# A change to a kernel

A Trainium2 kernel in raw Bass. Each change is traced through the code before it is run; then its result is given, and at the end why.

## The inputs

From the reference program:

~~~python
D_MODEL = 1024
BATCH = 1
SEQ = 256
DEPTH = 1
CHUNK = 64
EXPAND = 2
E_A = EXPAND * D_MODEL // 2
E_B = EXPAND * D_MODEL // 2
A_GROUPS = 8
A_BLOCK = 128
B_GROUPS = 8
CONV_WIDTH = 31
PLE_DIM = 256
NORM_EPS = 1e-6
LN_EPS = 1e-5
N_IN = 3 * E_A + 3 * E_B + 2 * D_MODEL
SPLIT_IDX = [E_A, 2 * E_A, 3 * E_A, 3 * E_A + E_B, 3 * E_A + 2 * E_B,
             3 * E_A + 3 * E_B, 3 * E_A + 3 * E_B + D_MODEL]
HEAD_DIM = 64
N_HEADS_A = 8
N_HEADS_B = 8
D_A = N_HEADS_A * HEAD_DIM
D_B = N_HEADS_B * HEAD_DIM
N_IDX_HEADS = 8
IDX_DIM = 64
D_RNN = 512
N_RNN_BLOCKS = 8
RNN_BLOCK = D_RNN // N_RNN_BLOCKS
CONV_WIDTH_2 = 4
LRU_C = 8.0
D_FF = 4 * D_MODEL
MOBA_BLOCK = 256
MOBA_TOPK = 3
DSA_MAX_TOPK = 256
Q_BLOCK = 128
N_BUCKETS = 32
MAX_DISTANCE = 128
N_BRANCHES = 3
N_ATTN_HEADS = N_HEADS_A + N_HEADS_B
EPS = 1e-6
NEG = -1e30
D_IN = sum(IN_SPLITS)
IN_OFFSETS = tuple(int(o) for o in np.cumsum(IN_SPLITS)[:-1])
_drawn_inputs = setup_inputs
def setup_inputs(seed=0):
    out = dict(first_inputs(seed))
    for name, value in second_inputs(seed + 1).items():
        if name != "x":
            out[name + "_2"] = value
    return out
def setup_inputs(seed=0):
    import zlib
    import numpy as np
    out = dict(_drawn_inputs(seed))
    spreads = {}
    factors = {'b_in': 3.315,
     'a_ln_g': 3.936,
     'a_ln_b': 6.404,
     'b_conv_b': 4.24,
     'b_gn_g': 3.392,
     'b_gn_b': 6.577,
     'ple_norm_g': 9.977,
     'b_r_2': 8.0,
     'b_i_2': 7.289,
     'a_bs': 2.895}
    for name, (base, spread) in spreads.items():
        noise = np.random.default_rng([zlib.crc32(name.encode()), seed]).standard_normal(out[name].shape)
        drawn = base * np.exp(spread * noise) if base else spread * noise
        out[name] = __import__('jax').numpy.asarray(drawn.astype(out[name].dtype))
    for name, factor in factors.items():
        out[name] = (out[name] * factor).astype(out[name].dtype)
    return out
~~~

## The kernel

This version passes the check below. Parts that the changes do not touch are left out, as marked.

~~~python
import numpy as np
import concourse.bass as bass
from concourse import mybir
from contextlib import ExitStack
F32 = mybir.dt.float32
F32R = mybir.dt.float32r
ALU = mybir.AluOpType
ACT = mybir.ActivationFunctionType
P = 128
S = 256
D = 1024
KD = D // P
# ... lines 13 to 19 left out
NT = 4
# ... lines 21 to 23 left out
NEG = -1e30
TAKEN = -3e38
EPS = 1e-6
LN_EPS = 1e-5
IDX_SCALE = (HEADS ** -0.5) * (DH ** -0.5)
UW = 2048
SLOTS = 3
LRU_C = 8.0
C_BIN, C_NORM, C_CONVB, C_GNG, C_GNB, C_PLE, C_FIN, C_MIX = 0, 64, 72, 80, 88, 96, 104, 112
D_MLP, D_CW2, D_CB2, D_BR, D_BI, D_LAM, D_LNG, D_LNB = 0, 8, 24, 28, 32, 36, 40, 48
def plan_units():
# ... lines 35 to 37 left out
    for kind, n in (("v", 4), ("u", 4), ("za", 4), ("zb", 4), ("ga", 4), ("gb", 4), ("pa", 4), ("pb", 4),
                    ("ple", 1), ("out", 4), ("ple2", 1), ("gate", 4), ("qi", 2), ("ki", 1), ("xc", 2),
                    ("yc", 2), ("kb", 2), ("qb", 2), ("vb", 2), ("qa", 2), ("ka", 2), ("va", 2),
                    ("g2", 12), ("pc2", 2), ("pb2", 2), ("pa2", 2), ("wo", 4), ("up", 1)):
# ... lines 42 to 46 left out
FIRST = {}
for _c, (_kind, _j) in enumerate(UNITS):
    if _j == 0:
        FIRST[_kind] = _c
ACT_DRAINS = ("ab", "ag", "v", "u", "za", "zb", "ga", "gb", "up")
DVE_DRAINS = ("pa", "pb", "out", "gate", "qi", "ki", "xc", "yc", "kb", "qb", "vb", "qa", "ka", "va", "g2",
              "pc2", "pb2", "pa2", "wo")
# ... lines 54 to 60 stand in the diff
HEAD_AT = 64
PAIRS = HEADS
ALONE_FROM, ALONE_END = 3, FIRST["gb"]
# ... lines 64 to 67 left out
def shared(c):
    return c < SHARED_END and UNITS[c][0] not in ("ki", "ple", "ple2")
# ... lines 70 to 78 left out
def block_program(nc, I, onehot, causal, scratch, out):
    ctx = ExitStack()
    with ctx:
# ... lines 82 to 89 left out
        b_hi, b_lo = sb("b_hi", [P, KD, S], F32R), sb("b_lo", [P, KD, S], F32R)
        c_hi, c_lo = sb("c_hi", [P, NT, S], F32R), sb("c_lo", [P, NT, S], F32R)
        xT = sb("xT", [P, KD, S])
# ... lines 93 to 101 left out
        sq1 = conv
# ... lines 103 to 112 left out
        sq2 = reg_d[:, 0:UW].rearrange("p (t s) -> p t s", t=KD)
        qi = reg_d[:, 0:1024].rearrange("p (t s) -> p t s", t=NT)
        ki = reg_d[:, 1024:1280]
# ... lines 116 to 150 left out
        rv_sb = reg_s[:, 2060:2444]
# ... lines 152 to 155 left out
        o1024 = sb("o1024", [P, P])
# ... lines 157 to 160 left out
        vec2 = sb("vec2", [P, 56])
        fm = sb("fm", [P, KD])
        r_bc = sb("r_bc", [P, S])
        r8_bc = sb("r8_bc", [P, S])
        r2_bc = sb("r2_bc", [P, S])
        r3_bc = sb("r3_bc", [P, S])
# ... lines 167 to 177 left out
        sp = sb("sp", [P, 8, NT])
# ... lines 179 to 183 left out
        M = [ctx.enter_context(nc.psum_tensor(f"misc{i}", [P, 512], F32)) for i in range(5)]
        names = """loaded0 loaded1 loaded2 ki_loaded x_loaded0 x_loaded1 vec_loaded vec2_loaded early_loaded
# ... lines 186 to 190 left out
            ya_lo yb_hi yb_lo mg_hi mg_lo x1_hi x1_lo sq_ready ms_ready r1_std gate_sig x2_ready
            b2_hi b2_lo sq12 ms2_ready s2_std s3_pre s3_std rb_ready rcol_T rcol_ready gfree dots
            relu_done sc_step bias_rows_T rv_ready heads_ready sq_summed y_mm pool_lo_ready scratch_stored
            bias_loaded0 bias_loaded1 xcc_ready ri_ready ri_act lru_act lru_dve yc_act g_act
# ... lines 195 to 201 stand in the diff
        bias_reloaded = [sems["bias_reloaded0"], sems["bias_reloaded1"]]
        Sm = sems
        block = ctx.enter_context(nc.Block())
# ... lines 205 to 207 left out
        def ring_view(ring, c):
            kind = UNITS[c][0]
            if kind == "ki":
# ... lines 211 to 213 left out
        off2 = {"qa": 0, "ka": 512, "va": 1024, "qb": 1536, "kb": 2048, "vb": 2560, "qi": 3072, "ki": 3584,
# ... lines 215 to 260 left out
        def _(sy):
# ... lines 262 to 264 left out
            def load(c):
# ... lines 266 to 271 left out
                if kind == "ki":
                    dst = slot3(raw, c % SLOTS, KD)
                    for half in range(2):
                        sy.dma_start(dst[:, :, 64 * half:64 * half + 64],
                                     w2[:, :, off2["ki"]:off2["ki"] + 64]).then_inc(Sm["ki_loaded"], 16)
# ... lines 277 to 281 left out
            for c in range(LOOP0):
# ... lines 283 to 307 left out
                if c == FIRST["gate"]:
                    sy.wait_ge(Sm["rv_ready"], 2)
# ... lines 310 to 337 left out
        def _(gp):
            for t, val in ((ident, 0.0), (ones, 1.0), (o128, 1.0 / P), (o1024, 1.0 / D)):
                gp.memset(t[:, :], val).then_inc(Sm["consts"], 1)
            gp.memset(sel_var[:, :, :], 0.0).then_inc(Sm["consts"], 1)
            gp.memset(sel_bc[:, :, :], 0.0).then_inc(Sm["consts"], 1)
            gp.wait_ge(Sm["consts"], 6)
            gp.affine_select(out=ident[:, :], in_=ident[:, :], compare_op=ALU.not_equal, fill=1.0, base=0,
                             pattern=[[-1, P]], channel_multiplier=1).then_inc(Sm["consts"], 1)
            gp.affine_select(out=sel_var[:, :, :], in_=sel_var[:, :, :], compare_op=ALU.not_equal, fill=1.0 / P,
                             base=0, pattern=[[1, NT], [-1, NT]], channel_multiplier=0).then_inc(Sm["consts"], 1)
# ... lines 348 to 354 stand in the diff
                if shared(c):
                    gp.wait_ge(Sm["hi_ready"], c + 1)
                    for w0 in (0, POOL_WORDS) if pool_alone(c) else (POOL_WORDS,):
                        cols = slice(w0, w0 + POOL_WORDS)
                        gp.tensor_tensor(wlo[:, c % SLOTS, cols], raw[:, c % SLOTS, cols],
                                         whi[:, c % SLOTS, cols].bitcast(F32), ALU.subtract
                                         ).then_inc(Sm["pool_lo_ready"], 1)
                if FIRST["out"] + 2 < c <= FIRST["out"] + 5:
                    n = c - FIRST["out"] - 2
                    gp.wait_ge(Sm["sq_ready"], n + 1)
                    if n > 1:
                        gp.wait_ge(Sm["sq_summed"], n - 1)
                    gp.tensor_tensor(sq1[:, 0:2, :], sq1[:, 0:2, :], sq1[:, 2 * n:2 * n + 2, :], ALU.add
# ... lines 368 to 371 left out
                if kind == "ag":
                    gp.wait_ge(Sm["act_drained"], c - 1)
                    a, g = (2 * j) % 3, (2 * j + 1) % 3
                    gp.tensor_tensor(h_pad[:, 2 * j:2 * j + 2, PAD:PAD + S],
                                     tmp[:, a, :].rearrange("p (t s) -> p t s", t=2),
                                     tmp[:, g, :].rearrange("p (t s) -> p t s", t=2), ALU.mult
                                     ).then_inc(Sm["h_ready"], 1)
                elif kind == "za":
                    gp.wait_ge(Sm["act_drained"], c - 1)
# ... lines 381 to 386 stand in the diff
                if h >= 2:
                    gp.wait_ge(Sm["z_ready"], h - 1)
                bt = bias_t[:, (h // 2) % 2, h % 2, :]
                gp.tensor_tensor(bkm[h % 2][:, 0:S], bt, keep[:, 0:S], ALU.add).then_inc(Sm["bkm_ready"], 1)
                gp.tensor_tensor(bkm[h % 2][:, S:S + P], bt[:, P:S], keep[:, S:S + P], ALU.add
                                 ).then_inc(Sm["bkm_ready"], 1)
                if h % 2:
                    pair = h // 2 + 2
                    gp.wait_ge(Sm["bkm_ready"], 2 * (h + 1))
                    load_bias(gp, pair)
            for pair in range(6, 8):
                gp.wait_ge(Sm["z_ready"], 2 * (pair - 1))
                load_bias(gp, pair)
        @block.scalar
        def _(act):
            chain = [0]
            def link(ins):
                chain[0] += 1
                ins.then_inc(Sm["achain"], 1)
                act.wait_ge(Sm["achain"], chain[0])
            act.wait_ge(Sm["consts"], 9)
            act.activation(table_probe[:, :], ones[0:1, 0:1], ACT.Sqrt)
            def hi(c):
                act.wait_ge(loaded[c % SLOTS], 16 * (c // SLOTS + 1))
                if UNITS[c][0] == "ki":
                    act.wait_ge(Sm["ki_loaded"], 32)
                if c >= SLOTS:
                    act.wait_ge(Sm["multiplied"], c - SLOTS + 1)
                act.activation(ring_view(whi, c), ring_view(raw, c), ACT.Copy).then_inc(Sm["hi_ready"], 1)
# ... lines 416 to 420 left out
            act.activation(rstd[:, :], rinv[:, :], ACT.Sqrt).then_inc(Sm["rstd_ready"], 1)
            hi(0)
            for k in range(KD):
                act.wait_ge(Sm["xn_ready"], k + 1)
                act.activation(a_hi[:, k, :], xn[:, k, :], ACT.Copy).then_inc(Sm["in_hi"], 1)
            hi(1)
            def drain_tiles(c, dst, func, col):
                act.wait_ge(Sm["multiplied"], c + 1)
                for n in range(2):
                    ins = act.activation(dst(n), U[c % SLOTS][:, S * n:S * n + S], func,
                                         bias=vec[:, col + n:col + n + 1])
# ... lines 432 to 435 left out
            def take_tmp():
# ... lines 437 to 440 left out
                elif n >= 11:
                    act.wait_ge(Sm["u_gated"], n - 10)
                return n % 3
            def gn_square(b):
                act.wait_ge(Sm["d_ready"], 2 * (b + 1))
                act.activation(gn_sq, conv[:, 4 * b:4 * b + 4, :], ACT.Square).then_inc(Sm["gsq_ready"], 1)
            def gn_std(b):
                act.wait_ge(Sm["gvar_ready"], b + 1)
                act.activation(gs, M[2][0:NT, 0:S], ACT.Sqrt, bias=LN_EPS).then_inc(Sm["gstd_ready"], 1)
            def gn_silu(b):
                act.wait_ge(Sm["hn_ready"], 2 * (b + 1))
                for t in range(4 * b, 4 * b + 4):
                    act.activation(conv[:, t, :], conv[:, t, :], ACT.Silu, bias=vec[:, C_GNB + t:C_GNB + t + 1],
                                   scale=vec[:, C_GNG + t:C_GNG + t + 1]).then_inc(Sm["silu_ready"], 1)
            for c in range(1, FIRST["pa"] + 1):
                kind, j = UNITS[c - 1]
                col = C_BIN + off1[kind] // P + 2 * j
# ... lines 458 to 460 left out
                if kind == "ab":
                    drain_tiles(c - 1, tmp_tile(take_tmp()), ACT.Identity, col)
                elif kind == "ag":
                    drain_tiles(c - 1, tmp_tile(take_tmp()), ACT.Sigmoid, col)
# ... lines 465 to 471 left out
                elif kind == "u":
                    drain_tiles(c - 1, lambda n, j=j: u_act[:, 2 * j + n, :], ACT.Gelu_apprx_tanh, col)
                elif kind == "za":
                    drain_tiles(c - 1, tmp_tile(take_tmp()), ACT.Silu, col)
                elif kind == "zb":
                    if j == 0:
                        act.wait_ge(Sm["wsT_ready"], 2)
                    drain_tiles(c - 1, lambda n, j=j: z_b[:, 2 * j + n, :], ACT.Silu, col)
                elif kind == "ga":
                    act.wait_ge(Sm["ya_lo"], j + 1)
                    drain_tiles(c - 1, lambda n, j=j: gate_a[:, 2 * j + n, :], ACT.Sigmoid, col)
                elif kind == "gb":
                    act.wait_ge(Sm["y_a"], j + 1)
                    drain_tiles(c - 1, lambda n, j=j: gate_b[:, 2 * j + n, :], ACT.Sigmoid, col)
# ... lines 486 to 495 left out
                if c == FIRST["u"] + 1:
                    act.wait_ge(Sm["vvar_ready"], 1)
                    act.activation(rstd[:, :], rinv[:, :], ACT.Sqrt).then_inc(Sm["vstd_ready"], 1)
# ... lines 499 to 511 left out
            hi(c + 3)
            gn_std(1)
            hi(c + 4)
            gn_silu(1)
            act.wait_ge(Sm["multiplied"], FIRST["pa"])
            for b in range(2):
                act.wait_ge(Sm["yb_ready"], 2 * (b + 1))
                act.activation(a_hi[:, 4 * b:4 * b + 4, :], conv[:, 4 * b:4 * b + 4, :], ACT.Copy
                               ).then_inc(Sm["yb_hi"], 1)
            hi(c + 5)
            for j in range(4):
                hi(FIRST["pb"] + 2 + j)
                act.wait_ge(Sm["mg_added"], j + 1)
# ... lines 525 to 530 stand in the diff
                act.wait_ge(Sm["dve_drained"], drained_count(c))
                for k in (2 * j, 2 * j + 1):
                    act.activation(a_hi[:, k, :], xT[:, k, :], ACT.Copy, scale=vec[:, C_PLE + k:C_PLE + k + 1]
# ... lines 534 to 564 stand in the diff
                    act.wait_ge(Sm["sc_step"], 2 * (h - 1))
                act.activation(relu_t[h % 2], M[h % 4][:, 0:384], ACT.Relu).then_inc(Sm["relu_done"], 1)
            def exps(h):
                act.wait_ge(Sm["z_ready"], h + 1)
                for r, cols in ((1, slice(0, S)), (0, slice(S, S + P))):
                    act.activation(z[h % 2][:, cols], z[h % 2][:, cols], ACT.Exp, bias=nmx[:, h, r:r + 1],
                                   accum_out=rs[:, h, r:r + 1]).then_inc(Sm["exp_done"], 1)
            def copy_pT(h):
# ... lines 573 to 575 left out
                act.activation(pT[h % 2], M[2 + h % 2][:, 0:384], ACT.Copy).then_inc(Sm["pT_copied"], 1)
# ... lines 577 to 580 left out
            for c in range(FIRST["qi"] + 1, FIRST["pc2"] + 1):
# ... lines 582 to 590 left out
                if c == LRU_AT + 1:
                    for t in range(NT):
                        act.wait_ge(Sm["ri_ready"], t + 1)
                        act.activation(lru_r[:, t, :], M[t][:, 0:S], ACT.Sigmoid, bias=vec2[:, D_BR + t:D_BR + t + 1])
                        act.activation(lru_i[:, t, :], M[t][:, S:2 * S], ACT.Sigmoid,
                                       bias=vec2[:, D_BI + t:D_BI + t + 1]).then_inc(Sm["ri_act"], 1)
                if c == LRU_AT + 2:
                    for t in range(NT):
                        col = sp[:, 7, t:t + 1]
                        if t == 0:
                            act.wait_ge(Sm["ri_act"], NT)
                            act.wait_ge(Sm["lam_ready"], 1)
# ... lines 603 to 605 left out
                if c == LRU_AT + 3:
                    act.wait_ge(Sm["lru_dve"], 1)
                    act.activation(lru_b, lru_b, ACT.Sqrt, scale=-1.0).then_inc(Sm["lru_act"], 1)
                if c == LRU_AT + 5:
                    act.wait_ge(Sm["lru_dve"], 4)
                    act.activation(c_hi[:, :, :], lru_a, ACT.Copy).then_inc(Sm["yc_hi"], 1)
# ... lines 612 to 618 left out
                t, odd = divmod(c - HEAD_AT, 2)
# ... lines 620 to 628 left out
            for j in range(6):
                if j < 4:
                    hi(FIRST["pc2"] + 3 + j)
                if j >= 4:
                    for half in range(2):
                        n = 2 * (j - 4) + half
                        act.wait_ge(Sm["mg_added"], 4 + n + 1)
                        act.activation(b_hi[:, 2 * n:2 * n + 2, :], merged[:, 2 * n:2 * n + 2, :], ACT.Copy,
                                       scale=0.5).then_inc(Sm["m2_hi"], 1)
# ... lines 638 to 660 left out
            def hi_at(slot, count_loaded, count_mult):
                act.wait_ge(loaded[slot], count_loaded)
                act.wait_ge(Sm["multiplied"], count_mult)
                act.activation(whi[:, slot, :], raw[:, slot, :], ACT.Copy).then_inc(Sm["hi_ready"], 1)
            def loop_body(i, last=False):
                for q in range(PAIRS_A_TURN):
                    for half in range(2):
# ... lines 668 to 671 left out
                        if half == 1:
# ... lines 673 to 678 left out
                            act.activation(b_hi[:, b:b + 2, :], tmp[:, 1, :].rearrange("p (t s) -> p t s", t=2),
                                           ACT.Copy).then_inc(Sm["h_hi"], 1)
# ... lines 681 to 684 left out
            for r in range(NR):
# ... lines 686 to 689 left out
                act.activation(rstd[:, r:r + 1], rinv[:, r:r + 1], ACT.Sqrt).then_inc(Sm["fin_std"], 1)
        @block.vector
        def _(ve):
            chain = [0]
            def link(ins):
                chain[0] += 1
                ins.then_inc(Sm["vchain"], 1)
                ve.wait_ge(Sm["vchain"], chain[0])
            def col(t, n):
                return t[:, n:n + 1]
            def lo(c):
                if pool_alone(c):
                    return
                ve.wait_ge(Sm["hi_ready"], c + 1)
                dst, src, part = ring_view(wlo, c), ring_view(raw, c), ring_view(whi, c)
                if shared(c):
                    dst, src, part = (ap[:, 0:UW - POOL_WORDS] for ap in (dst, src, part))
                ve.tensor_tensor(dst, src, part.bitcast(F32), ALU.subtract).then_inc(Sm["lo_ready"], 1)
            def split_lo(dst, src, part, done):
                ve.tensor_tensor(dst, src, part.bitcast(F32), ALU.subtract).then_inc(Sm[done], 1)
# ... lines 710 to 713 left out
            ve.reciprocal(rinv[:, :], rinv[:, :]).then_inc(Sm["rinv_ready"], 1)
# ... lines 715 to 738 left out
            ve.tensor_copy(vec2[:, :], M[4][:, 384:440]).then_inc(Sm["vecs_ready"], 1)
# ... lines 740 to 743 left out
            def conv_taps(n):
                for _ in range(n):
# ... lines 746 to 756 left out
                    if k == 0:
                        ve.wait_ge(Sm["h_ready"], pair + 2)
                        ve.tensor_scalar(dst, h_pad[:, t, 0:S], col(w_conv, t), col(vec, C_CONVB + t),
                                         ALU.mult, ALU.add).then_inc(Sm["tap"], 1)
                    else:
                        ve.scalar_tensor_tensor(dst, h_pad[:, t, k:k + S], col(w_conv, k * KD + t), acc,
                                                ALU.mult, ALU.add).then_inc(Sm["tap"], 1)
            def gn_center(b):
                for h in range(2):
                    ve.wait_ge(Sm["conv_mean"], 2 * b + h + 1)
                    tiles = conv[:, 4 * b + 2 * h:4 * b + 2 * h + 2, :]
                    ve.tensor_tensor(tiles, tiles, two(M[h][:, :]), ALU.subtract).then_inc(Sm["d_ready"], 1)
            def gn_recip(b):
                ve.wait_ge(Sm["gstd_ready"], b + 1)
                ve.reciprocal(gr, gs).then_inc(Sm["grcp_ready"], 1)
# ... lines 772 to 783 left out
            for c in range(1, FIRST["pa"] + 1):
# ... lines 785 to 793 left out
                if c == 4:
                    for b in range(4):
                        ve.wait_ge(Sm["xT_raw"], b + 1)
                        ve.tensor_copy(xT[:, 2 * b:2 * b + 2, :], two(M[b][:, :])).then_inc(Sm["xT_raw_ready"], 1)
# ... lines 798 to 806 left out
                if kind == "v" and j == 3:
# ... lines 808 to 811 left out
                    ve.reciprocal(rinv[:, :], rinv[:, :]).then_inc(Sm["vvar_ready"], 1)
                if kind == "u" and j == 1:
                    ve.wait_ge(Sm["vstd_ready"], 1)
                    for r in range(NR):
                        ve.tensor_scalar(v_rows[:, r, :], v_rows[:, r, :], mv[:, r, 0:1], rstd[:, r:r + 1],
                                         ALU.subtract, ALU.mult).then_inc(Sm["vn_ready"], 1)
                if kind == "za":
# ... lines 819 to 821 left out
                    for g in (2 * j, 2 * j + 1):
                        ve.scalar_tensor_tensor(mix[:, g, :].rearrange("p (b i) -> p b i", b=NR),
# ... lines 824 to 826 left out
                                                ).then_inc(Sm["mix_ready"], 1)
                    ve.wait_ge(Sm["mix_ready"], 2 * (j + 1))
                    ve.wait_ge(Sm["u_gated"], j + 1)
# ... lines 830 to 871 left out
            for j in range(4):
                c = FIRST["pb"] + j
                lo(c + 2)
# ... lines 875 to 880 left out
                ve.tensor_tensor(tiles, tiles, two(tmp[:, j % 3, :]), ALU.add).then_inc(Sm["mg_added"], 1)
                ve.wait_ge(Sm["mg_hi"], j + 1)
                split_lo(b_lo[:, 2 * j:2 * j + 2, :], tiles, b_hi[:, 2 * j:2 * j + 2, :], "mg_lo")
            ve.wait_ge(Sm["late_loaded"], 16 * 7)
# ... lines 885 to 894 stand in the diff
                ve.wait_ge(Sm["multiplied"], c + 1)
                tiles = xT[:, 2 * j:2 * j + 2, :]
                if j == 0:
                    ve.wait_ge(Sm["xT_raw_ready"], 4)
                ve.tensor_tensor(tiles, tiles, two(U[c % SLOTS][:, :]), ALU.add).then_inc(Sm["dve_drained"], 1)
                for k in (2 * j, 2 * j + 1):
                    ve.wait_ge(Sm["x1_hi"], k + 1)
# ... lines 902 to 925 stand in the diff
                ve.wait_ge(Sm["multiplied"], c + 1)
                if j == 3:
# ... lines 928 to 953 stand in the diff
            bc8 = r8_bc[:, :].rearrange("p (a s) -> p a s", a=1).to_broadcast([P, 2, S])
            def score_step(h):
                ve.wait_ge(Sm["relu_done"], h + 1)
                for r, cols in ((1, slice(0, S)), (0, slice(S, S + P))):
# ... lines 958 to 960 left out
                    else:
                        ve.wait_ge(Sm["sc_step"], 2 * h - (r == 1))
                        ve.scalar_tensor_tensor(score[:, cols], relu_t[h % 2][:, cols], wi[:, r, h:h + 1],
                                                score[:, cols], ALU.mult, ALU.add).then_inc(Sm["sc_step"], 1)
# ... lines 965 to 976 left out
            def logits(h):
# ... lines 978 to 988 left out
                for r, cols, b in ((1, slice(0, S), b1), (0, slice(S, S + P), b0)):
                    ve.tensor_tensor_reduce(out=z[h % 2][:, cols], in0=M[h % 2][:, cols], in1=b, scale=1.0,
                                            scalar=-3.4e38, op0=ALU.add, op1=ALU.max, accum_out=mx[:, h, r:r + 1]
                                            ).then_inc(Sm["mx_ready"], 1)
                ve.wait_ge(Sm["mx_ready"], 2 * (h + 1))
# ... lines 994 to 1003 left out
            for c in range(FIRST["qi"] + 1, FIRST["pc2"] + 1):
# ... lines 1005 to 1007 left out
                if kind == "qi":
                    drain(d, qi[:, 2 * j:2 * j + 2, :], bc)
                elif kind == "ki":
# ... lines 1011 to 1014 left out
                    ve.tensor_tensor(ki, U[d % SLOTS][:, 0:S], r_bc[:, :], ALU.mult).then_inc(Sm["rcol_ready"], 1)
# ... lines 1016 to 1031 left out
                elif kind in ("vb", "va"):
# ... lines 1033 to 1038 left out
                elif kind == "g2":
                    if j >= 3:
                        ve.wait_ge(Sm["g_act"], j - 2)
                    elif j == 0:
# ... lines 1043 to 1048 stand in the diff
                if IDX_AT < c <= IDX_AT + 4:
                    for h in (2 * (c - IDX_AT - 1), 2 * (c - IDX_AT - 1) + 1):
                        score_step(h)
                if c == IDX_AT + 4:
                    for r, cols in ((1, slice(0, S)), (0, slice(S, S + P))):
                        ve.wait_ge(Sm["sc_step"], 16)
                        ve.wait_ge(Sm["late_loaded"], 16 * 7)
                        ve.scalar_tensor_tensor(score[:, cols], score[:, cols], IDX_SCALE, causal_sb[:, cols],
                                                ALU.mult, ALU.add).then_inc(Sm["sc_step"], 1)
                if kind == "xc" and j == 1:
                    ve.wait_ge(Sm["xcc_ready"], 1)
                    ve.wait_ge(Sm["dve_drained"], drained_count(d))
                    for k in range(TAPS2):
                        for t in range(NT):
# ... lines 1063 to 1066 left out
                            else:
                                ve.wait_ge(Sm["xcc_ready"], NT * (k - 1) + t + 2)
                                ve.scalar_tensor_tensor(xcc[:, t, :], xc[:, t, k:k + S],
                                                        col(vec2, D_CW2 + NT * k + t), xcc[:, t, :], ALU.mult,
                                                        ALU.add).then_inc(Sm["xcc_ready"], 1)
                if TOP_AT <= c < TOP_AT + 4:
                    top_rounds(KEEP // 8 // 4)
                if c == TOP_AT + 4:
                    ve.wait_ge(Sm["km_step"], 4 * (KEEP // 8))
                    ve.tensor_scalar(keep, score, -2e38, NEG, ALU.is_gt, ALU.mult).then_inc(Sm["km_ready"], 2)
# ... lines 1077 to 1096 left out
                t, odd = divmod(c - HEAD_AT, 2)
# ... lines 1098 to 1118 left out
                    dst = tiles if kind == "pc2" else two(tmp[:, half, :])
# ... lines 1120 to 1149 left out
            for j in range(4):
# ... lines 1151 to 1153 left out
                if j == 0:
                    ve.wait_ge(Sm["x3_ready"], KD)
                ve.tensor_tensor(tiles, tiles, two(U[c % SLOTS][:, :]), ALU.add).then_inc(Sm["dve_drained"], 1)
# ... lines 1157 to 1167 left out
            ve.reciprocal(rr[:, 0, :], rinv[:, :]).then_inc(Sm["r4_ready"], 1)
# ... lines 1169 to 1204 left out
            for r in range(NR):
                ve.wait_ge(Sm["fin_ssq"], r + 1)
                link(ve.tensor_scalar(rinv[:, r:r + 1], ssq[:, r:r + 1], 1.0 / D, EPS, ALU.mult, ALU.add))
                ve.reciprocal(rinv[:, r:r + 1], rinv[:, r:r + 1]).then_inc(Sm["fin_inv"], 1)
# ... lines 1209 to 1214 left out
        def _(pe):
# ... lines 1216 to 1250 left out
            def arriving(units, h, l, arrive, early=6, between=None):
                def tile_products(c, k):
                    hs, ls = slot3w(whi, c % SLOTS, KD), slot3w(wlo, c % SLOTS, KD)
                    for n in range(2):
                        dst, cols = U[c % SLOTS][:, S * n:S * n + S], slice(P * n, P * n + P)
                        pe.matmul(dst, hs[:, k, cols], h[:, k, :], start=k == 0 and n == 0, stop=False,
                                  skip_group_check=True)
                        pe.matmul(dst, ls[:, k, cols], h[:, k, :], start=False, stop=False, skip_group_check=True)
                        arrive(k, 1)
                        ins = pe.matmul(dst, hs[:, k, cols], l[:, k, :], start=False, stop=k == KD - 1,
                                        skip_group_check=True)
                    return ins
                for c in units:
                    begin(c)
                    for k in range(early):
                        arrive(k, 0)
                        tile_products(c, k)
                if between is not None:
                    between()
                for c in units:
                    for k in range(early, KD):
                        arrive(k, 0)
                        ins = tile_products(c, k)
                    ins.then_inc(Sm["multiplied"], 1)
            def arrival(hi_done, lo_done, tiles_each=1, before=0):
                def arrive(k, part):
                    pe.wait_ge(Sm[lo_done if part else hi_done], before + k // tiles_each + 1)
                return arrive
# ... lines 1279 to 1305 left out
            def conv_mean(b):
                pe.wait_ge(Sm["tap"], TAPS * NT * (b + 1))
                if b == 0:
                    pe.wait_ge(Sm["mix_ready"], KD)
# ... lines 1310 to 1377 left out
            columns(FIRST["pa"] + 1, b_hi, b_lo)
            conv_bc(1)
            columns(FIRST["pa"] + 2, b_hi, b_lo)
            columns(FIRST["pa"] + 3, b_hi, b_lo)
# ... lines 1382 to 1387 left out
                    ins = product(M[bank + n // 2][:, S * (n % 2):S * (n % 2) + S],
                                  weights(c % SLOTS, 2, P * n, P * n + P), tiles(c_hi, c_lo), 2)
                ins.then_inc(Sm["multiplied"], 1)
# ... lines 1391 to 1401 stand in the diff
            per_layer(FIRST["ple2"], 2)
            def mean_square():
                pe.wait_ge(Sm["sq_summed"], 3)
                pe.wait_ge(Sm["rv_ready"], 2)
                for k in range(2):
                    ins = pe.matmul(M[4][:, 0:S], o1024[:, :], sq1[:, k, :], start=k == 0, stop=k == 1)
                ins.then_inc(Sm["ms_ready"], 1)
# ... lines 1409 to 1423 stand in the diff
                    pe.wait_ge(Sm["relu_done"], 2 * (pair - 1))
                banks = [M[(2 * pair) % 4], M[(2 * pair + 1) % 4]]
                for bank, q in zip(banks, halves):
                    pe.matmul(bank[:, 0:S], qi[q, pair, P:S], ki[q, :], start=True, stop=True)
                for bank, q in zip(banks, halves):
                    pe.matmul(bank[:, S:S + P], qi[q, pair, 0:P], ki[q, 0:P], start=True, stop=True
# ... lines 1430 to 1464 left out
            def attention(c):
                t, odd = divmod(c - HEAD_AT, 2)
                if not odd:
                    if 1 <= t <= PAIRS:
                        probs_T(t - 1)
                    if 0 <= t < PAIRS:
# ... lines 1471 to 1477 stand in the diff
                elif kind == "ki":
                    begin(c)
                    product(U[c % SLOTS][:, 0:S], weights(c % SLOTS, KD, 0, P), tiles(b_hi, b_lo), KD)
                    for r in range(NR):
                        ins = product(U[c % SLOTS][:, S + HEADS * r:S + HEADS * r + HEADS], row_tiles(b_hi, b_lo, r),
                                      weights(c % SLOTS, KD, P, P + HEADS), KD)
# ... lines 1484 to 1490 stand in the diff
                        ins = pe.matmul(M[3][:, r:r + 1], r_bc[0:1, P * r:P * r + P], ones[0:1, 0:1], start=True,
                                        stop=True)
                    ins.then_inc(Sm["rcol_T"], 1)
                if IDX_AT <= c < IDX_AT + 4:
                    if c == IDX_AT:
                        pe.wait_ge(Sm["dve_drained"], drained_count(FIRST["ki"]))
# ... lines 1497 to 1610 left out
~~~

## The check

Each version is built for the chip and then run in the instruction-level simulator with its race detector on. The run must end, and the outputs must be finite and agree with the reference within bounds. A version can fail by a data race, a semaphore race, a deadlock, NaN or inf, wrong values, a read of memory that it has not written, or a refusal by the build. The simulator fills memory that was never written with NaN and refuses most reads of bytes that still belong to an earlier tile.

## Change 1, to the kernel above

~~~diff
--- before.py
+++ after.py
@@ -54,7 +54,7 @@
 TAPS_A_STEP = 9
 GN_AT = 22
 POOL_WORDS = 1024
-SHARED_END = 64
+SHARED_END = 28
 IDX_AT = 54
 TOP_AT = 58
 LRU_AT = 58
@@ -195,7 +195,7 @@
             km_ready bkm_ready s_mm z_ready exp_done p_ready t_mm pT_copied pv_mm o_hi o_lo yc_hi
             yc_lo m2_hi m2_lo x4_hi x4_lo x4T x4_copied r4_ssq r4_ready sq_up h_hi h_lo fin_y
             fin_ssq fin_inv fin_std fin_out stored bias_reloaded0 bias_reloaded1 mg_added km_step
-            mx_ready x3_ready u_gated mix_ready lam_abs lam_exp lam_ready""".split()
+            mx_ready x3_ready u_gated mix_ready sq1_done sq2_done sq1_summed sq2_summed s2_ready r2_done lam_abs lam_exp lam_ready""".split()
         sems = {n: sem(n) for n in names}
         loaded = [sems["loaded0"], sems["loaded1"], sems["loaded2"]]
         bias_loaded = [sems["bias_loaded0"], sems["bias_loaded1"]]
@@ -348,7 +348,7 @@
             gp.affine_select(out=sel_bc[:, :, :], in_=sel_bc[:, :, :], compare_op=ALU.not_equal, fill=1.0, base=0,
                              pattern=[[-1, NT], [0, P]], channel_multiplier=1).then_inc(Sm["consts"], 1)
             gp.memset(h_pad[:, :, 0:PAD], 0.0).then_inc(Sm["h_ready"], 1)
-            for c in range(SHARED_END):
+            for c in range(FIRST["gate"] + 1):
                 if c == FIRST["pa"] + 4:
                     gp.wait_ge(Sm["yb_ready"], 4)
                     gp.memset(w_gates, 0.0).then_inc(Sm["gfree"], 1)
@@ -381,6 +381,17 @@
                     gp.tensor_tensor(u_act[:, 2 * j:2 * j + 2, :], u_act[:, 2 * j:2 * j + 2, :],
                                      tmp[:, (8 + j) % 3, :].rearrange("p (t s) -> p t s", t=2), ALU.mult
                                      ).then_inc(Sm["u_gated"], 1)
+            for n in range(1, 4):
+                gp.wait_ge(Sm["sq1_done"], n + 1)
+                if n > 1:
+                    gp.wait_ge(Sm["sq1_summed"], n - 1)
+                gp.tensor_tensor(sq1[:, 0:2, :], sq1[:, 0:2, :], sq1[:, 2 * n:2 * n + 2, :], ALU.add
+                                 ).then_inc(Sm["sq1_summed"], 1)
+                gp.wait_ge(Sm["sq2_done"], n + 1)
+                if n > 1:
+                    gp.wait_ge(Sm["sq2_summed"], n - 1)
+                gp.tensor_tensor(sq2[:, 0:2, :], sq2[:, 0:2, :], sq2[:, 2 * n:2 * n + 2, :], ALU.add
+                                 ).then_inc(Sm["sq2_summed"], 1)
             gp.wait_ge(Sm["km_ready"], 2)
             for h in range(HEADS):
                 wait_bias(gp, h // 2)
@@ -525,6 +536,8 @@
                 act.activation(b_hi[:, 2 * j:2 * j + 2, :], merged[:, 2 * j:2 * j + 2, :], ACT.Copy
                                ).then_inc(Sm["mg_hi"], 1)
             hi(FIRST["out"] + 1)
+            act.wait_ge(Sm["lam_abs"], 1)
+            act.activation(sp[:, 1, :], sp[:, 0, :], ACT.Exp, scale=-1.0).then_inc(Sm["lam_exp"], 1)
             for j in range(4):
                 c = FIRST["out"] + j
                 hi(c + 2)
@@ -534,31 +547,31 @@
                                    ).then_inc(Sm["x1_hi"], 1)
                 act.activation(sq1[:, 2 * j:2 * j + 2, :], xT[:, 2 * j:2 * j + 2, :], ACT.Square
                                ).then_inc(Sm["sq_ready"], 1)
-            act.wait_ge(Sm["lam_abs"], 1)
-            act.activation(sp[:, 1, :], sp[:, 0, :], ACT.Exp, scale=-1.0).then_inc(Sm["lam_exp"], 1)
             hi(FIRST["gate"] + 1)
+            hi(FIRST["gate"] + 2)
             act.wait_ge(Sm["ms_ready"], 1)
             act.activation(r3_bc[:, :], M[4][:, 0:S], ACT.Sqrt, bias=EPS).then_inc(Sm["r1_std"], 1)
+            def gated_hi(j):
+                for k in (2 * j, 2 * j + 1):
+                    act.activation(b_hi[:, k, :], xT[:, k, :], ACT.Copy, scale=fm[:, k:k + 1]
+                                   ).then_inc(Sm["b2_hi"], 1)
             for j in range(4):
                 c = FIRST["gate"] + j
                 act.wait_ge(Sm["dve_drained"], drained_count(c))
                 act.activation(tmp[:, j % 3, :], tmp[:, j % 3, :], ACT.Sigmoid).then_inc(Sm["gate_sig"], 1)
+                hi(c + 3)
+                act.wait_ge(Sm["x2_ready"], j + 1)
                 if j < 3:
-                    hi(c + 2)
-                act.wait_ge(Sm["x2_ready"], j + 1)
-                for k in (2 * j, 2 * j + 1):
-                    act.activation(b_hi[:, k, :], xT[:, k, :], ACT.Copy, scale=fm[:, k:k + 1]
-                                   ).then_inc(Sm["b2_hi"], 1)
-                act.activation(sq1[:, 2 * j:2 * j + 2, :], xT[:, 2 * j:2 * j + 2, :], ACT.Square)
+                    gated_hi(j)
+                act.activation(sq1[:, 2 * j:2 * j + 2, :], xT[:, 2 * j:2 * j + 2, :], ACT.Square
+                               ).then_inc(Sm["sq1_done"], 1)
                 for k in (2 * j, 2 * j + 1):
                     ins = act.activation(sq2[:, k, :], xT[:, k, :], ACT.Square, scale=vec[:, C_FIN + k:C_FIN + k + 1])
-                ins.then_inc(Sm["sq12"], 1)
-            hi(FIRST["qi"] + 1)
-            hi(FIRST["qi"] + 2)
-            act.wait_ge(Sm["ms2_ready"], 1)
-            act.activation(r3_bc[:, :], M[4][:, 0:S], ACT.Sqrt, bias=EPS).then_inc(Sm["s2_std"], 1)
+                ins.then_inc(Sm["sq2_done"], 1)
+            gated_hi(3)
             act.wait_ge(Sm["s3_pre"], 1)
-            act.activation(r3_bc[:, :], r8_bc[:, :], ACT.Sqrt, bias=EPS).then_inc(Sm["s3_std"], 1)
+            act.activation(r3_bc[:, :], r8_bc[:, :], ACT.Sqrt).then_inc(Sm["s3_std"], 1)
+            act.activation(r2_bc[:, :], M[4][:, 0:S], ACT.Sqrt, bias=EPS).then_inc(Sm["s2_std"], 1)
             def relus(h):
                 act.wait_ge(Sm["dots"], h + 1)
                 if h >= 2:
@@ -885,10 +898,25 @@
             ve.tensor_copy(heads_sb.rearrange("b (h a) -> b h a", a=COPIES),
                            relb_sb.rearrange("b (h a) -> b h a", a=1).to_broadcast([32, 2 * HEADS, COPIES])
                            ).then_inc(Sm["heads_ready"], 1)
+            lam = vec2[:, D_LAM:D_LAM + NT]
+            ve.scalar_tensor_tensor(sp[:, 0, :], lam, -1.0, lam, ALU.mult, ALU.max).then_inc(Sm["lam_abs"], 1)
             lo(FIRST["out"] + 1)
-            ve.wait_ge(Sm["bias_rows_T"], 1)
-            ve.tensor_copy(rv_sb[:, 0:S], M[4][:, 0:S]).then_inc(Sm["rv_ready"], 1)
-            ve.memset(rv_sb[:, S:384], NEG).then_inc(Sm["rv_ready"], 1)
+            def log_first():
+                ve.wait_ge(Sm["lam_exp"], 1)
+                link(ve.tensor_scalar(sp[:, 2, :], sp[:, 1, :], 2.0, None, ALU.add))
+                link(ve.reciprocal(sp[:, 3, :], sp[:, 2, :]))
+                link(ve.tensor_tensor(sp[:, 2, :], sp[:, 1, :], sp[:, 3, :], ALU.mult))
+                link(ve.tensor_tensor(sp[:, 3, :], sp[:, 2, :], sp[:, 2, :], ALU.mult))
+                link(ve.tensor_scalar(sp[:, 4, :], sp[:, 3, :], 1.0 / 15, 1.0 / 13, ALU.mult, ALU.add))
+            def log_terms(*odds):
+                for odd in odds:
+                    link(ve.tensor_tensor(sp[:, 4, :], sp[:, 4, :], sp[:, 3, :], ALU.mult))
+                    link(ve.tensor_scalar(sp[:, 4, :], sp[:, 4, :], 1.0 / odd, None, ALU.add))
+            def log_last():
+                link(ve.scalar_tensor_tensor(sp[:, 4, :], sp[:, 4, :], 2.0, sp[:, 2, :], ALU.mult, ALU.mult))
+                link(ve.tensor_scalar(sp[:, 5, :], lam, -1.0, 0.0, ALU.mult, ALU.max))
+                link(ve.tensor_tensor(sp[:, 6, :], sp[:, 4, :], sp[:, 5, :], ALU.add))
+                ve.tensor_scalar(sp[:, 7, :], sp[:, 6, :], -LRU_C, None, ALU.mult).then_inc(Sm["lam_ready"], 1)
             for j in range(4):
                 c = FIRST["out"] + j
                 lo(c + 2)
@@ -902,24 +930,26 @@
                     ve.scalar_tensor_tensor(a_lo[:, k, :], xT[:, k, :], col(vec, C_PLE + k),
                                             a_hi[:, k, :].bitcast(F32), ALU.mult, ALU.subtract
                                             ).then_inc(Sm["x1_lo"], 1)
-            lam = vec2[:, D_LAM:D_LAM + NT]
-            ve.scalar_tensor_tensor(sp[:, 0, :], lam, -1.0, lam, ALU.mult, ALU.max).then_inc(Sm["lam_abs"], 1)
-            ve.wait_ge(Sm["lam_exp"], 1)
-            link(ve.tensor_scalar(sp[:, 2, :], sp[:, 1, :], 2.0, None, ALU.add))
-            link(ve.reciprocal(sp[:, 3, :], sp[:, 2, :]))
-            link(ve.tensor_tensor(sp[:, 2, :], sp[:, 1, :], sp[:, 3, :], ALU.mult))
-            link(ve.tensor_tensor(sp[:, 3, :], sp[:, 2, :], sp[:, 2, :], ALU.mult))
-            link(ve.tensor_scalar(sp[:, 4, :], sp[:, 3, :], 1.0 / 15, 1.0 / 13, ALU.mult, ALU.add))
-            for odd in (11, 9, 7, 5, 3, 1):
-                link(ve.tensor_tensor(sp[:, 4, :], sp[:, 4, :], sp[:, 3, :], ALU.mult))
-                link(ve.tensor_scalar(sp[:, 4, :], sp[:, 4, :], 1.0 / odd, None, ALU.add))
-            link(ve.scalar_tensor_tensor(sp[:, 4, :], sp[:, 4, :], 2.0, sp[:, 2, :], ALU.mult, ALU.mult))
-            link(ve.tensor_scalar(sp[:, 5, :], lam, -1.0, 0.0, ALU.mult, ALU.max))
-            link(ve.tensor_tensor(sp[:, 6, :], sp[:, 4, :], sp[:, 5, :], ALU.add))
-            ve.tensor_scalar(sp[:, 7, :], sp[:, 6, :], -LRU_C, None, ALU.mult).then_inc(Sm["lam_ready"], 1)
+                if j == 0:
+                    log_first()
+                    log_terms(11)
+                    ve.wait_ge(Sm["bias_rows_T"], 1)
+                    ve.tensor_copy(rv_sb[:, 0:S], M[4][:, 0:S]).then_inc(Sm["rv_ready"], 1)
+                    ve.memset(rv_sb[:, S:384], NEG).then_inc(Sm["rv_ready"], 1)
+                elif j == 1:
+                    log_terms(9, 7, 5)
+                elif j == 2:
+                    log_terms(3, 1)
+                    log_last()
             lo(FIRST["gate"] + 1)
             ve.wait_ge(Sm["r1_std"], 1)
             link(ve.reciprocal(r_bc[:, :], r3_bc[:, :]))
+            def gated_lo(j):
+                for k in (2 * j, 2 * j + 1):
+                    ve.wait_ge(Sm["b2_hi"], k + 1)
+                    ve.scalar_tensor_tensor(b_lo[:, k, :], xT[:, k, :], col(fm, k),
+                                            b_hi[:, k, :].bitcast(F32), ALU.mult, ALU.subtract
+                                            ).then_inc(Sm["b2_lo"], 1)
             for j in range(4):
                 c = FIRST["gate"] + j
                 bc = r_bc[:, :].rearrange("p (a s) -> p a s", a=1).to_broadcast([P, 2, S])
@@ -928,26 +958,20 @@
                     ve.wait_ge(Sm["x2_ready"], 1)
                 ve.tensor_tensor(two(tmp[:, j % 3, :]), two(U[c % SLOTS][:, :]), bc, ALU.mult
                                  ).then_inc(Sm["dve_drained"], 1)
+                if j:
+                    gated_lo(j - 1)
+                lo(c + 2)
                 ve.wait_ge(Sm["gate_sig"], j + 1)
                 link(ve.tensor_tensor(tmp[:, j % 3, :], tmp[:, j % 3, :], M[j][:, :], ALU.mult))
                 tiles = xT[:, 2 * j:2 * j + 2, :]
                 ve.tensor_tensor(tiles, tiles, two(tmp[:, j % 3, :]), ALU.add).then_inc(Sm["x2_ready"], 1)
-                if j < 3:
-                    lo(c + 2)
-                for k in (2 * j, 2 * j + 1):
-                    ve.wait_ge(Sm["b2_hi"], k + 1)
-                    ve.scalar_tensor_tensor(b_lo[:, k, :], xT[:, k, :], col(fm, k),
-                                            b_hi[:, k, :].bitcast(F32), ALU.mult, ALU.subtract
-                                            ).then_inc(Sm["b2_lo"], 1)
-            lo(FIRST["qi"] + 1)
+            gated_lo(3)
             lo(FIRST["qi"] + 2)
-            ve.wait_ge(Sm["s2_std"], 1)
-            link(ve.reciprocal(r2_bc[:, :], r3_bc[:, :]))
-            link(ve.tensor_tensor(r8_bc[:, :], M[0][:, 0:S], r2_bc[:, :], ALU.mult))
-            ve.tensor_tensor(r8_bc[:, :], r8_bc[:, :], r2_bc[:, :], ALU.mult).then_inc(Sm["s3_pre"], 1)
+            ve.wait_ge(Sm["ms2_ready"], 1)
+            link(ve.tensor_scalar(r8_bc[:, :], M[4][:, 0:S], EPS, EPS * EPS, ALU.mult, ALU.add))
+            ve.tensor_tensor(r8_bc[:, :], M[0][:, 0:S], r8_bc[:, :], ALU.add).then_inc(Sm["s3_pre"], 1)
             ve.wait_ge(Sm["s3_std"], 1)
-            link(ve.reciprocal(r_bc[:, :], r3_bc[:, :]))
-            ve.tensor_tensor(r_bc[:, :], r_bc[:, :], r2_bc[:, :], ALU.mult).then_inc(Sm["rb_ready"], 1)
+            ve.reciprocal(r_bc[:, :], r3_bc[:, :]).then_inc(Sm["rb_ready"], 1)
             ve.wait_ge(Sm["rb_ready"], 1)
             link(ve.tensor_scalar(r8_bc[:, :], r_bc[:, :], DH ** -0.5, None, ALU.mult))
             bc = r_bc[:, :].rearrange("p (a s) -> p a s", a=1).to_broadcast([P, 2, S])
@@ -1043,6 +1067,8 @@
                         ve.wait_ge(Sm["yc_act"], 2)
                     drain(d, two(tmp[:, j % 3, :]), bc)
                 if kind == "qi" and j == 1:
+                    ve.wait_ge(Sm["s2_std"], 1)
+                    link(ve.reciprocal(r2_bc[:, :], r2_bc[:, :]))
                     for k in range(KD):
                         ve.scalar_tensor_tensor(xT[:, k, :], xT[:, k, :], col(vec, C_FIN + k), r2_bc[:, :],
                                                 ALU.mult, ALU.mult).then_inc(Sm["x3_ready"], 1)
@@ -1391,11 +1417,11 @@
             pe.wait_ge(Sm["pT_lo"], 1)
             pe.wait_ge(Sm["hn_ready"], 4)
             per_layer(FIRST["ple"], 0)
+            arriving([FIRST["out"]], b_hi, b_lo, arrival("mg_hi", "mg_lo", 2))
             pe.wait_ge(Sm["late_loaded"], 16 * 7)
             pe.wait_ge(Sm["heads_ready"], 1)
             pe.matmul(M[4][:, 0:S], heads_sb, onehot_sb[:, 0:S], start=True, stop=True
                       ).then_inc(Sm["bias_rows_T"], 1)
-            arriving([FIRST["out"]], b_hi, b_lo, arrival("mg_hi", "mg_lo", 2))
             for j in range(1, 4):
                 columns(FIRST["out"] + j, b_hi, b_lo)
             pe.wait_ge(Sm["gstd_ready"], 2)
@@ -1409,15 +1435,15 @@
             arriving([FIRST["gate"]], a_hi, a_lo, arrival("x1_hi", "x1_lo"), between=mean_square)
             for j in range(1, 4):
                 columns(FIRST["gate"] + j, a_hi, a_lo)
-            pe.wait_ge(Sm["r1_std"], 1)
-            for j in range(4):
+            def mean_squares():
+                pe.wait_ge(Sm["r1_std"], 1)
                 pe.wait_ge(Sm["x2_ready"], 1)
-                pe.wait_ge(Sm["sq12"], j + 1)
-                for dst, sq in ((M[4], sq1), (M[0], sq2)):
-                    for k in (2 * j, 2 * j + 1):
-                        ins = pe.matmul(dst[:, 0:S], o1024[:, :], sq[:, k, :], start=k == 0, stop=k == KD - 1)
-            ins.then_inc(Sm["ms2_ready"], 1)
-            pe.wait_ge(Sm["b2_lo"], KD)
+                for dst, sq, summed in ((M[4], sq1, "sq1_summed"), (M[0], sq2, "sq2_summed")):
+                    pe.wait_ge(Sm[summed], 3)
+                    for k in range(2):
+                        ins = pe.matmul(dst[:, 0:S], o1024[:, :], sq[:, k, :], start=k == 0, stop=k == 1)
+                ins.then_inc(Sm["ms2_ready"], 1)
+            arriving([FIRST["qi"], FIRST["qi"] + 1], b_hi, b_lo, arrival("b2_hi", "b2_lo"), between=mean_squares)
             halves = [slice(0, DH), slice(DH, 2 * DH)]
             def dots(pair):
                 if pair >= 2:
@@ -1471,7 +1497,7 @@
                         scores(t)
                 elif 1 <= t <= PAIRS:
                     values(t - 1)
-            for c in range(FIRST["qi"], FIRST["pc2"]):
+            for c in range(FIRST["ki"], FIRST["pc2"]):
                 kind, j = UNITS[c]
                 if kind in ("vb", "va"):
                     rows_out(c, b_hi, b_lo)
@@ -1484,7 +1510,7 @@
                     ins.then_inc(Sm["multiplied"], 1)
                 else:
                     columns(c, b_hi, b_lo)
-                if c == FIRST["qi"] + 1:
+                if c == FIRST["ki"]:
                     pe.wait_ge(Sm["rb_ready"], 1)
                     pe.wait_ge(Sm["x2_ready"], 4)
                     for r in range(NR):
~~~

### Trace

1. Hunks in order.
 - SHARED_END 64→28: changes `shared(c)`, and so who writes `wlo`.
 - Names: adds sq1_done, sq2_done, sq1_summed, sq2_summed, s2_ready, r2_done.
 - Pool loop: `range(SHARED_END)` → `range(FIRST["gate"] + 1)`.
 - Pool: adds sums over sq1 and sq2.
 - Act: Exp on `sp` moves ahead of the out loop. The gate loop has one more `hi` ahead, `gated_hi`, split square semaphores, and new s3/s2 roots.
 - Vector: lam_abs moves earlier, the log series is cut up inside the out loop, and rv_sb is written at j=0. `gated_lo` trails by one j. r8/r_bc get a new formula.
 - Vector, qi j=1: waits s2_std and inverts r2_bc there.
 - PE: the bias-rows matmul into M[4] follows the first out unit. `mean_squares` runs between the halves of units qi and qi+1. The loop starts at ki, and rcol_T moves to ki.

2. Unit numbers. With four ab and four ag units first (SPLIT sizes 1024, 256 columns a unit): v 8, u 12, za 16, zb 20, ga 24, gb 28, pa 32, pb 36, ple 40, out 41, ple2 45, gate 46, qi 50, ki 52. This agrees with `tmp[:, (8 + j) % 3, :]` for za.

3. Pool loop length. Does range(47) lose a trip? The visible bodies need c=36 (gfree) and c=44,45,46 (`FIRST["out"] + 2 < c <= FIRST["out"] + 5`). c=46 is the last trip, so all three remain. Lines 368 to 371 are left out.

4. Low halves for c≥28. `shared(c)` is false, so Pool skips and Vector's `lo` takes the whole `ring_view`. It waits `hi_ready` c+1, and `hi(c)` waited `multiplied` c-2, so the old wlo slot is free. The PE and sync counts for pool_lo_ready stand in left-out lines; nothing printed fixes them at 64.

5. Pool loses its hi_ready waits before `gp.memset(w_gates, 0.0)` at c=36. Could it run too soon? It still waits yb_ready 4. The group-1 values need silu from `gn_silu(1)`, which act issues after hi(35) and hi(36). The old wait, hi_ready 36, is covered through that chain.

6. lam chain. Vector increments lam_abs before lo(42). Act, after hi(42), waits lam_abs 1, writes `sp[:,1]` and increments lam_exp. Vector waits lam_exp in out j=0. Vector reaches lam_abs needing only mg_hi 4 and late_loaded, and act has issued all four mg_hi beforehand. There is no cycle. The terms run 11 at j=0, 9,7,5 at j=1, 3,1 at j=2, then `log_last`: the same six odds, each linked. lam_ready rises once.

7. bias rows. PE: unit 41, then the matmul into M[4], then 42. Vector at j=0 drains 41, waits x1_hi 1 and 2, then bias_rows_T, and writes rv_sb. Does sync's `rv_ready` 2 at c=46 stall this? Vector at j=0 needs only lo(43), whose load precedes 46. Then mean_square waits rv_ready 2 before rewriting M[4]; between them the visible PE work goes to U and to per_layer at 2. Where heads_sb lies is in left-out lines; its first write is still closed by heads_ready.

8. Act gate loop, `hi` order: old 47, 48, 49, 50, 51, 52; new 47, 48, then c+3 = 49, 50, 51, 52. The set and order are the same. hi(48) waits multiplied 46, meaning ple2 (45) done; PE issues ple2 before unit 46 and it does not need ms_ready. hi(49) at j=0 waits multiplied 47, and unit 46 has been drained by then. hi(52) at j=3 needs raw slot 1 free after lo(49), which Vector issues at j=1.

9. Vector gate loop: lo(c+2) = 48, 49, 50, 51, then lo(52). Does lo before the gate_sig wait form a loop? At j=1 lo(49) needs act's j=0 hi(49), which stands ahead of act's wait on x2_ready 1. At j=1 `gated_lo(0)` waits b2_hi 2, which act issues after x2_ready 1, already incremented at j=0. At j=3 `gated_lo(2)` needs b2_hi 6 from act's j=2, after x2_ready 3. No cycle.

10. sq1. Act's gate squares follow x2_ready, which follows r1_std, which follows ms_ready, so PE has finished the earlier sums. Pool n=1 waits sq1_done 2 and reads tiles 0–3; n=3 waits 4 and reads 6–7. Act's later writes go to tiles 2j, disjoint from 0:2 after j=0. In-place steps are chained by sq1_summed n-1. sq2 does the same, with the increment on the second of two activations; ScalarE is strict FIFO by the Trainium skill's PSUM page. Both operands are F32 in SBUF, legal for Pool. PE waits each sum at 3.

11. sq2 lies in reg_d 0:2048 and qi in 0:1024. Vector's qi drain follows ms2_ready, after PE has read sq2.

12. PE `arriving([50, 51])`. Phase one needs k=0..5: b2_hi 6 and b2_lo 6, which is j≤2. begin(51) presumably needs lo(51), Vector's j=3, and U[0] drained of unit 48, j=2. Then mean_squares waits sq1_summed 3, from sq1_done 4; act issues it at j=3 before `gated_hi(3)`, which needs nothing from PE's second phase. k=6,7 need `gated_lo(3)`, before Vector's ms2_ready wait. It runs through. U[2] and U[0] are separate banks, so each unit's start clears only its own bits.

13. M[0] for sq2: the prior reader is Vector at gate j=0, closed by x2_ready 1. M[4]: the prior reader is act's r1 root, closed by r1_std.

14. Arithmetic. Old r_bc = r2/sqrt(m2·r2²+eps) with r2² = 1/(m1+eps), which equals 1/sqrt(m2 + eps·m1 + eps²). New: r8 = M[4]·EPS + EPS², plus M[0], root, reciprocal. Identical. `tensor_tensor` takes one PSUM input (M[0]) and one SBUF, which the PSUM page allows.

15. Act now reads M[4] after s3_std, so rb_ready no longer covers that read. Does PE write M[4] before it ends? Vector's read of M[4] precedes s3_pre, so the two readers do not meet. The visible PE work after rb_ready uses M[3] (rcol) and M[0..3] (dots); dots of pair 2 waits relu_done, which act increments after this root in its FIFO. The values matmuls come after unit 64, behind exp and pT copies. Closed for what is printed.

16. r2_bc: act writes it, then increments s2_std; Vector waits s2_std at qi j=1, inverts in place under `link`, then x3 reads. Act's reads of xT precede s2_std, so the xT overwrite is safe.

17. rcol_T now comes after ki's product. M[3]'s last reader is closed by x2_ready 4. Vector's wait on rcol_T is left out; the printed qi drains use `bc` only, and the rcol_ready increment stands in the ki branch. With the wait there, PE issues ki and rcol without needing it.

18. Weighing: no printed line shows a cycle, an uncovered access or a changed value. The riskiest new access is act's late read of M[4], closed by the relu_done wait ahead of later PE work. Residual doubt lies in the left-out counts and aliases. The forecast is a pass.

Verdict before the run: it passes the check (chance of passing: 80 in 100).

### Result

The version passed the check. It also gave the right result on a Trainium2 chip.

## Why change 1 passed

A near version failed with a data race:

~~~text
PsumBankConflict: PSUM bank conflict (core 0): Activation READ(misc4) and the earlier DVE READ(misc4) both use PSUM bank 7, partitions 0-31, and nothing orders them: the earlier instruction is DVE instruction #437 and engine Activation is only synchronized with DVE instructions through #433.
[cut]
~~~

From that version to this one:

~~~diff
--- before.py
+++ after.py
@@ -570,8 +570,7 @@
                 ins.then_inc(Sm["sq2_done"], 1)
             gated_hi(3)
-            act.wait_ge(Sm["ms2_ready"], 1)
-            act.activation(r2_bc[:, :], M[4][:, 0:S], ACT.Sqrt, bias=EPS).then_inc(Sm["s2_std"], 1)
             act.wait_ge(Sm["s3_pre"], 1)
             act.activation(r3_bc[:, :], r8_bc[:, :], ACT.Sqrt).then_inc(Sm["s3_std"], 1)
+            act.activation(r2_bc[:, :], M[4][:, 0:S], ACT.Sqrt, bias=EPS).then_inc(Sm["s2_std"], 1)
             def relus(h):
                 act.wait_ge(Sm["dots"], h + 1)
~~~

The place most easily broken is PSUM tensor misc4, which two engines now read after `ms2_ready`. Vector reads it in `link(ve.tensor_scalar(r8_bc[:, :], M[4][:, 0:S], EPS, EPS * EPS, ALU.mult, ALU.add))`; act reads it for `r2_bc`.

In the passing version act first meets `act.wait_ge(Sm["s3_pre"], 1)`. That increment sits on Vector's following instruction, which comes after the `link` wait on the misc4 read. So Vector's read has completed before act's root of `M[4]` is issued.

In the near version act waited only for `ms2_ready` and read `M[4]` ahead of the `s3_pre` wait. Both engines were then released by the same PE increment with nothing between them. The message names just this: "Activation READ(misc4) and the earlier DVE READ(misc4)" on bank 7, nothing ordering them. The move of that read below the `s3_pre` wait, with its own `ms2_ready` wait dropped as no longer needed, is the whole difference.

The rule comes from the message and from the Trainium skill's PSUM page, which agree: two engines on one bank and quadrant at once collide, reads against reads included. The page measured that pairing on the chip as an error with mostly wrong data; the near version on a chip is not run.

The trace in hindsight. Step 15 decided it: "Vector's read of M[4] precedes s3_pre, so the two readers do not meet." That is the pair in the near version's message.

Steps 4, 7, 15 and 17 leaned on left-out lines: the `pool_lo_ready` counts, where `heads_sb` lies, later PE writes to misc4, and Vector's wait on `rcol_T`. Step 12 presumed what `begin` waits for. The pass settles these for the simulator, and the right result on the chip agrees.

To carry over. When a change lets a second engine read a PSUM bank, check that a semaphore raised after the first engine's read has completed stands before the second read; a shared wait on the producer orders neither reader against the other.
